# Two-layer transformer trunk with gated linear attention, forgetting attention and feed-forward

A Trainium2 kernel in Tile, and a series of changes to it. Each change is traced through the code, then its result is given.

The kernel keeps the residual stream in four SBUF tiles `x` and runs a gated linear attention layer, a forgetting attention layer and a feed-forward block after each. Activations are held as high and low float32r parts in `bufA` and `bufB`, built from couples with one slot per tag, and TensorE multiplies them by weights that stream through the rings `raws`, `his` and `los`. Some chunk pairs use precomputed sums so that seven products replace eight, and some of these sums borrow the slots of idle couples. `preparing` squares and transposes each finished quarter of `x`, sends it to a `far` tile in DRAM with `far_away`, brings it back with `land` and splits it into chunks with `take`. Tile orders all accesses by recorded dependencies and slot releases, while `issue_after` only places instructions behind others on one engine.

## The inputs

The reference program's inputs, by name, type and shape:

~~~text
x: float32 [1, 256, 2048]
mem: float32 [1, 256, 2048]
norm_mix: float32 [2, 2048]
norm_ffn: float32 [2, 2048]
norm_mem: float32 [2048]
norm_final: float32 [2048]
mem_w_kv: float32 [2, 2048, 1024]
gla_w_in: float32 [1, 2048, 5648]
gla_w_gate_up: float32 [1, 16, 1024]
gla_b_gate: float32 [1, 1024]
gla_norm: float32 [1, 1536]
gla_w_out: float32 [1, 2048, 2048]
fox_kv_norm: float32 [2048]
fox_w_kv: float32 [2048, 3084]
fox_b_f: float32 [12]
fox_w_in: float32 [1, 2048, 2048]
fox_w_out: float32 [1, 2048, 2048]
ffn_w_up: float32 [2, 2048, 11264]
ffn_conv_w: float32 [2, 3, 11264]
ffn_conv_b: float32 [2, 11264]
ffn_w_down: float32 [2, 5632, 2048]
~~~

## The kernel

This version passes the check below. Parts that the changes do not touch are left out, as marked.

~~~python
import functools
import math
from contextlib import ExitStack, nullcontext
import numpy as np
import concourse.bacc as bacc
import concourse.bass as bass
import concourse.tile as tile
from concourse import mybir
from concourse._compat import with_exitstack
from concourse.bass_utils import run_bass_kernel_spmd
F32 = mybir.dt.float32
F32R = mybir.dt.float32r
I32 = mybir.dt.int32
AF = mybir.ActivationFunctionType
ALU = mybir.AluOpType
PSUM = bass.MemoryType.PSUM
P = 128
T = 256
D = 2048
KC = D // P
HID = 5632
EPS = 1e-6
GLA_H, DK, DV = 4, 256, 384
FOX_H, HD = 12, 128
MEM_H = 4
RANK = 16
TAU = 16.0
BIG = 1e30
PARTS = ((0, 16), (16, 28), (28, 44))
RING = 16
SEVEN_UP = (6,)
SEVEN_DOWN = {4: 0, 10: 1, 20: 0, 34: 1}
SEVEN_MORE = 11
MORE_IN = (1, 2, 5, 6, 7, 8, 9, 10)
SCRATCH = 2048
SLOTS = 5
RAW_GUESTS = 3
PUT_OFF = {16: 21}
FIRST_DOWN = (10,)
UP_STEPS = ({6: 6}, {4: 6, 9: 11}, {1: 2, 5: 6, 10: 11}, {5: 6, 10: 11})
THIRD, THIRD_IN = 2, (5, 8)
LATER_IN = (2, 10)
LEVELS = (64, 16, 4)
VERSIONS = ((0, 48), (48, 32), (80, 16))
NVER = 96
NUNIT = 1024
AHEAD = 300
WARM = 7
FV_PARTS = ((0, 376), (376, 764), (764, 1152), (1152, 1536))
G_Q, G_K, G_V = 0, 1024, 2048
G_R = G_V + GLA_H * DV
G_OG = G_R + RANK
G_MQ = G_OG + GLA_H * DV
F_K, F_V, F_L = 0, 1536, 3072
# ... lines 55 to 57 left out
    def fm(key, w, c0, kcs=full):
        out.append((key, w, kcs, [(c0, 256)], 4))
    def tm(key, w, c0, n, kcs=full, more=()):
        out.append((key, w, kcs, [(c0, n), *more], 2))
# ... lines 62 to 76 left out
    def ffn(l):
        for p, (lo, hi) in enumerate(PARTS):
            for j in range(lo, hi, 4):
                cols = [(c + (j + i) * P, 2 * P) for i in (0, 2) for c in (0, HID)]
                out.append((("up", l, j), ("ffn_w_up", l), full, cols, 1))
            last = p == len(PARTS) - 1
            for f in (0, 2):
                if f and last:
                    break
                out.append((("down", l, p, f), ("ffn_w_down", l), list(range(lo, hi)), [(f * 512, 1024)], 1))
            for f in (2, 3) if last else ():
                tm(("down", l, p, f), ("ffn_w_down", l), f * 512, 512, list(range(lo, hi)))
# ... lines 89 to 114 left out
_GAINS = ("mix0", "mix1", "ffn0", "ffn1", "mem", "kv")
C_GAIN = {g: i * KC for i, g in enumerate(_GAINS)}
G_N = len(_GAINS) * KC
C_GN = 0
C_BG = C_GN + 12
C_BF = C_BG + 8
C_N = C_BF + 1
M_ID, M_FOX, M_SCAN, M_LVL = 0, 128, 384, 640
M_EYE = M_LVL + NVER * len(LEVELS)
M_N = M_EYE + 64
@with_exitstack
def _trunk(ctx: ExitStack, tc: tile.TileContext, xt, xtok, memt, wp, wgu, gns, gfin, cnv, par, msk, out):
    nc = tc.nc
    where, _ = _layout()
    V, S, TE = nc.vector, nc.scalar, nc.tensor
    const = ctx.enter_context(tc.tile_pool(name="const", bufs=1))
    wpool = ctx.enter_context(tc.tile_pool(name="wpool", bufs=4))
    rear = ctx.enter_context(tc.tile_pool(name="rear", bufs=1, side="right"))
    x = [rear.tile([P, 2, 512], F32, name=f"x{f}") for f in range(4)]
    sm = ctx.enter_context(tc.tile_pool(name="small", bufs=2))
    sm.tile([P, 16], F32, name="even", tag="even", bufs=1)
    pacc = ctx.enter_context(tc.tile_pool(name="pacc", bufs=4, space=PSUM))
    dram = ctx.enter_context(tc.tile_pool(name="turnd", bufs=1, space=bass.MemoryType.DRAM))
    pwork = ctx.enter_context(tc.tile_pool(name="pwork", bufs=1, space=PSUM))
    gains = const.tile([P, G_N], F32, name="gains")
    couples = {}
    def place(buf, i, dtype=F32R):
        k = i // 2
        if i % 2 == 0:
            couples[buf, k] = const.tile([P, 2, 2, T], dtype, name=f"{buf}{k}", tag=f"{buf}{k}")
        return couples[buf, k][:, i % 2]
    bufA, bufB = [[place(t, i) for i in range(KC)] for t in "AB"]
    mk = [const.tile([P, MEM_H, T], F32, name=f"mk{l}", tag=f"mk{l}") for l in range(2)]
    mv = [const.tile([P, 2, MEM_H * HD], F32, name=f"mv{l}", tag=f"mv{l}") for l in range(2)]
    mask = const.tile([P, M_SCAN], F32, name="mask")
    onesr = const.tile([P, P], F32R, name="onesr")
    part = const.tile([P, P], F32, name="part")[:, :C_N]
# ... lines 152 to 155 left out
    def gain(name, i):
        c = C_GAIN[name] + i
        return gains[:, c : c + 1]
    with tc.high_priority(offset=2 * AHEAD):
        V.memset(bufB[KC - 1].bitcast(F32), 0.0)
        warm = pwork.tile([P, 512], F32, name="ps_o", tag="o", bufs=1)
# ... lines 162 to 164 left out
    class Ring:
        def __init__(self, home):
            self.slots, self.coming = [home[:, i * NUNIT : (i + 1) * NUNIT] for i in range(SLOTS)], []
        def take(self):
            self.slots.append(self.slots.pop(0))
            return self.slots[-1]
        def join(self):
            self.slots[:0] = self.coming
            del self.coming[:]
        def leave(self, guests):
            self.slots[:] = [s for s in self.slots if not any(s is g for g in guests)]
    raws = Ring(rear.tile([P, SLOTS * NUNIT], F32, name="raw"))
    his, los = [Ring(wpool.tile([P, SLOTS * NUNIT], F32R, name=name, tag=name, bufs=1)) for name in ("whi", "wlo")]
    scratch = [sm]
    parked = []
    def work(tag, bufs=1):
        return pwork.tile([P, 512], F32, name="ps_" + tag, tag=tag, bufs=bufs)
# ... lines 182 to 219 left out
    def proj_fm(key, src, evac, between=None):
        panels_fm([key], src, [evac], [(0, 0, 0), (0, 1, 0), (0, 0, 1), (0, 1, 1), (0, 2, 1), (0, 3, 1), (0, 2, 0),
                                       (0, 3, 0)], between)
    def panels_fm(keys, src, evacs, turns, between=None):
        units = [where[key] for key in keys]
        acc = [[work("s", 2) if p == 1 else pacc.tile([P, 512], F32, name="acc", tag="acc") for _ in range(2)]
# ... lines 226 to 248 left out
    def whole(a):
        t = scratch[0].tile([P, T], F32, name="part1", tag="part1", bufs=2)
        S.activation(t, a[:, T:], AF.Copy)
        r = scratch[0].tile([P, T], F32, name="wholes", tag="wholes", bufs=2)
        V.tensor_tensor(r, a[:, :T], t, ALU.add)
        return r
    def proj_tm(key, src, evac, spare=None, first=None):
# ... lines 256 to 258 left out
        acc = [pacc.tile([P, 512], F32, name="acc", tag="acc") for _ in range(2)]
# ... lines 260 to 286 left out
    def panel_tm(key, src, evac, second=False):
# ... lines 288 to 293 left out
        def step(i):
            if i == 0:
                acc.extend(work("s", 2) if second else pacc.tile([P, 512], F32, name="acc", tag="acc")
# ... lines 297 to 312 left out
    def rows_tm(key, src, evac):
# ... lines 314 to 319 left out
        def step(i, blocks=(0, 1), hold=None):
            if not acc:
                acc.extend(pacc.tile([P, 512], F32, name="acc", tag="acc") for _ in range(2))
# ... lines 323 to 343 left out
    def pair_steps(units, src, sums, flip, pool, early, late, at_step):
# ... lines 345 to 363 left out
        def mm(name, x, w, last):
            if name not in bank:
                tag, bufs = tags[name]
                bank[name] = (pacc.tile([P, 512], F32, name="acc", tag="acc") if tag == "acc" else work(tag, bufs))
# ... lines 368 to 370 left out
        def tok(k, b):
            return [src[k][:, part, b * P : (b + 1) * P] for part in range(2)]
        def three(name, x, w, last=False):
            for i, (a, b) in enumerate(((0, 0), (1, 0), (0, 1))):
                r = mm(name, x[a], w[b], last and i == 2)
            return r
        places = (("p2", 0, 0), ("p4", 1, 0), ("p3", 0, 1), ("x", 1, 1))
        for k in plan:
# ... lines 379 to 424 left out
            yield k
    def token_sums(r, dst):
        t = r.rearrange("p s (b n) -> p s b n", b=2)
        a11, a21, a12, a22 = (t[:, s, b] for s in range(2) for b in range(2))
# ... lines 429 to 433 left out
    def run(step, hooks={}, count=8):
        for u in range(count):
            step(u)
            hooks.get(u, int)()
# ... lines 438 to 443 left out
    def add_to(f):
        return lambda b, a: V.tensor_tensor(x[f][:, b, :], x[f][:, b, :], a, ALU.add)
    def turned(pool, bank, width, col, parts=False):
        t = pool.tile([P, T], F32, name="narrow", tag="tmp", bufs=5)
        nc.gpsimd.memset(t, 0.0)
        def take(b, a):
            o = [t[:, b * P + i : b * P + i + width] for i in (0, 32, 64)]
            if not parts:
                S.activation(o[0], a, AF.Copy, scale=col[:, b : b + 1])
                return
            for i in range(2):
                S.activation(o[i].bitcast(F32R), a, AF.Copy, scale=col[:, b : b + 1])
            V.scalar_tensor_tensor(o[2], a, col[:, b : b + 1], o[0], ALU.mult, ALU.subtract)
        def turn():
            for b in range(2):
                bs = slice(b * P, (b + 1) * P)
                TE.transpose(bank[:, bs], t[:, bs], ident)
            return bank[:, :T]
        return take, turn
    def split(dst, i, src, g=None, alone=False):
        hi, lo = dst[i][:, 0, :], dst[i][:, 1, :]
        if g is None:
            S.activation(hi, src, AF.Copy)
            V.tensor_tensor(lo, src, hi.bitcast(F32), ALU.subtract)
        else:
# ... lines 469 to 472 left out
            V.scalar_tensor_tensor(lo, src, g, hi.bitcast(F32), ALU.mult, ALU.subtract)
    def split_turned(dst, i, z, name):
        g = gain(name, i)
        hi, lo = (dst[i][:, part, :].rearrange("p (b q j) -> p b q j", b=2, q=4) for part in range(2))
        src = z[:, :, i % 4].rearrange("p q b j -> p b q j")
        S.activation(hi, src, AF.Copy, scale=g)
        for b in range(2):
            V.scalar_tensor_tensor(lo[:, b], src[:, b], g, hi[:, b].bitcast(F32), ALU.mult, ALU.subtract)
    class Norm:
        def __init__(self, n, tag="x"):
            self.n, self.tag = n, tag
            self.acc = self.y = self.r = None
        def add(self, src):
            sq = sm.tile([P, T], F32, name="sq", tag="sq", bufs=2)
            S.activation(sq, src, AF.Square)
            if self.acc is None:
                self.acc = sq
            else:
                acc = scratch[0].tile([P, T], F32, name="ssq", tag="ssq", bufs=2)
                V.tensor_tensor(acc, self.acc, sq, ALU.add)
                self.acc = acc
        def mean(self):
# ... lines 495 to 498 left out
            v = sm.tile([P, 2], F32, name="nv", tag="nv")
            V.tensor_scalar(v, ps[:, 0 : P + 1 : P], 1.0 / self.n, EPS, ALU.mult, ALU.add)
            return v
        def newton(self, y, v, times):
            t = sm.tile(list(y.shape), F32, name="nt", tag="nt" + str(y.shape[1]))
# ... lines 504 to 508 left out
        def col(self):
            if self.y is None:
                v = self.mean()
                if self.tag == "o":
                    self.y = sm.tile([P, 2], F32, name="ny", tag="nyo")
# ... lines 514 to 517 left out
                i1 = sm.tile([P, 2], I32, name="ni", tag="ni")
                V.tensor_scalar(i1, v.bitcast(I32), 1, None, ALU.arith_shift_right)
                self.y = sm.tile([P, 2], F32, name="ny", tag="ny" + self.tag)
# ... lines 521 to 523 left out
        def row(self):
            if self.r is None:
                y = self.col()
                y2 = [sm.tile([P, 2, 1], F32R, name=f"y{i}", tag=f"y{i}") for i in range(2)]
# ... lines 528 to 530 left out
                for i, yi in enumerate(y2):
                    dg = sm.tile([P, 2, P], F32R, name="dg", tag="sq", bufs=2)
# ... lines 533 to 535 left out
                self.r = (scratch[0] if self.tag == "x" else sm).tile([P, T], F32, name="row", tag="row" + self.tag, bufs=1)
                self.made = S.activation(self.r, pr[:, :T], AF.Copy)
            return self.r
    class StreamNorm(Norm):
        def __init__(self):
            super().__init__(D)
            self.sums = sm.tile([P, 2, 8], F32, name="sums", tag="sums")
        def add(self, f, b):
            for i in range(2):
                sq = sm.tile([P, T], F32, name="sq", tag="sq", bufs=2)
                S.activation(sq, x[f][:, b, i * T : (i + 1) * T], AF.Square,
                             accum_out=self.sums[:, b, 2 * f + i : 2 * f + i + 1])
        def mean(self):
            s = sm.tile([P, 2], F32, name="nm", tag="nm")
            V.tensor_reduce(s, self.sums, axis=mybir.AxisListType.X, op=ALU.add)
            v = sm.tile([P, 2], F32, name="nv", tag="nv")
            V.tensor_scalar(v, s, 1.0 / D, EPS, ALU.mult, ALU.add)
            return v
    def move(dst, src, on_act=lambda q, c: False):
        for q in range(4):
            for c in range(4):
                (nc.scalar if on_act(q, c) else nc.sync).dma_start(
                    dst[32 * c : 32 * (c + 1), q], src[32 * q : 32 * (q + 1), c])
    def far_away(pool, src, n, queue=nc.sync):
        far = pool.tile([P, 4 * T], F32, name="far", tag="far", bufs=3)
        sent.append(queue.dma_start(far[:, : 4 * n], src[:, : 4 * n]))
        blocks = far[:, : 4 * n].rearrange("(q i) (c n) -> c i q n", q=4, c=4)
        def back(dst):
            for c in range(4):
                last_one = queue.dma_start(dst[32 * c : 32 * (c + 1), : 4 * n].rearrange("i (q n) -> i q n", q=4), blocks[c])
            sent.append(last_one)
        return back
    def move_far(pool, dst, src, n):
        far_away(pool, src, n)(dst)
    def flat(t):
        return t.rearrange("p c k b j -> p (c k b j)")
    def blocks_of(t):
        return t.rearrange("p (c k b j) -> p c k b j", c=4, k=4, b=2)
    def by_run(t):
        return t.rearrange("p (b q j) -> p q b j", b=2, j=32)
    def turn_out(y, done):
        def evac(b, a):
            with tc.high_priority(offset=AHEAD):
                V.transpose(y[:, :, :, b, :], a.rearrange("p (k c i) -> p c k i", c=4, i=32))
            if b:
                done(far_away(dram, flat(y), T))
        return evac
    def some(q, c):
        return c == 1 or c == 3 and q < 2
    def halves(dst, src):
        S.activation(dst[0], src, AF.Copy)
        V.tensor_tensor(dst[1], src, dst[0].bitcast(F32), ALU.subtract)
# ... lines 588 to 593 left out
    def in_parts(out, lhs, rhs, first=True, last=True):
        for i, (a, b) in enumerate(((0, 0), (0, 1), (1, 0))):
            TE.matmul(out, lhs[a], rhs[b], start=first and i == 0, stop=last and i == 2)
    def mem_softmax(pool, kv, q, hd, b):
        ps = work("s", 2)
        in_parts(ps[:, :T], [t[:, b * P : (b + 1) * P] for t in q], [t[:, hd % 2, :] for t in kv[hd // 2]])
        mn = sm.tile([P, 1], F32, name="mn", tag="mn", bufs=4)
        V.tensor_reduce(mn, ps[:, :T], axis=mybir.AxisListType.X, op=ALU.min)
        p = pool.tile([P, T], F32, name="p", tag="tmp", bufs=5)
        rs = sm.tile([P, 1], F32, name="rs", tag="rs", bufs=4)
# ... lines 604 to 606 left out
    def shares(p, rsum):
        rc = sm.tile([P, 1], F32, name="rc", tag="rc", bufs=4)
        V.reciprocal(rc, rsum)
        V.tensor_scalar(p, p, rc, None, ALU.mult)
# ... lines 611 to 616 left out
    def mem_scores(pool, kv, q, hd, y):
        q2 = [pool.tile([P, T], F32R, name="mqp", tag="tmp", bufs=5) for _ in range(2)]
# ... lines 619 to 622 left out
    def by_blocks(t):
        return t.rearrange("p (q h k b j) -> p q h k b j", q=4, h=2, k=2, b=2)
    def split_blocks(dst, i, ps):
        hi, lo = (dst[i][:, part, :].rearrange("p (b q j) -> p b q j", b=2, q=4) for part in range(2))
        src = ps.rearrange("p (q b j) -> p b q j", q=4, b=2)
        S.activation(hi, src, AF.Copy)
        V.tensor_tensor(lo, src, hi.bitcast(F32), ALU.subtract)
    def mem_values(pool, kv, pair, z, dst):
        for hd in range(2 * pair, 2 * pair + 2):
            pts = [pool.tile([P, 512], F32R, name="pts", tag="ed", bufs=2) for _ in range(2)]
# ... lines 633 to 637 left out
    with tc.tile_pool(name="load", bufs=1) as lp:
        mraw = [lp.tile([P, KC + 4 * T], F32, name=f"mt{i}") for i in range(4)]
# ... lines 640 to 651 left out
            def chunk(i):
                for c in ((i,) if u < 3 else range(2)):
                    split(bufA, 2 * u + c, mt[g][:, 2 * half + c, :], mraw[0][:, 2 * u + c : 2 * u + c + 1],
                          u == c == 0)
            def second_chunk():
                if u:
                    s = slice(at + T, at + 2 * T)
                    nc.sync.dma_start(mraw[g][:, s], memt[g, :, s])
# ... lines 660 to 664 left out
        def mv_out(l):
            return lambda b, a: S.activation(mv[l][:, b, :], a, AF.Copy, scale=nrm.col()[:, b : b + 1])
        sq, acc = [lp.tile([P, 4, T], F32, name=n) for n in ("sq4", "ssq4")]
# ... lines 668 to 688 left out
        xf = [lp.tile([P, T], F32, name=f"xf{i}") for i in range(KC)]
# ... lines 690 to 719 left out
    def gla(nx):
        h, mix = bufB, bufA
        with tc.tile_pool(name="near", bufs=1) as near, tc.tile_pool(name="gla", bufs=1) as gp:
            scratch[0] = gp
            gmask = gp.tile([P, 5 * P], F32, name="gmask")[:, : M_N - M_SCAN]
# ... lines 725 to 730 left out
            glr = gp.tile([P, T], F32R, name="glr")
            def values(hd):
                return near.tile([P, 2, DV], F32, name="gv", tag="gv", bufs=2)
# ... lines 734 to 740 left out
            later = gp.tile([P, 9, T], F32, name="later")
# ... lines 742 to 747 left out
            def gates(hd):
                bc = gp.tile([P, 2, T], F32, name="bc", tag="bc", bufs=2)
                raw = gp.tile([P, DK], F32, name="wgraw", tag="wgraw")
                nc.sync.dma_start(raw, wgu[hd])
                wg = gp.tile([P, DK], F32R, name="wg", tag="wg")
                S.activation(wg, raw, AF.Copy)
                V.tensor_tensor(wg[32:64], raw[32:64], wg[32:64].bitcast(F32), ALU.subtract)
                for c in range(2):
# ... lines 756 to 759 left out
                    e = gp.tile([P, T], F32, name="ge", tag="tmp", bufs=5)
# ... lines 761 to 763 left out
                    mz = gp.tile([P, T], F32, name="gm", tag="tmp", bufs=5)
# ... lines 765 to 769 left out
            qrow = gp.tile([P, T], F32, name="qrow")
            count = [0]
            away = []
            def turning(key):
                y, z = spare[2 * (count[0] % 2) :][:2]
                count[0] += 1
                return panel_tm(key, h, turn_out(y, lambda back: away.append((back, z))))
            def back():
# ... lines 778 to 780 left out
                return z
            def scaled(dst, z, k, row):
                V.tensor_tensor(by_run(dst), z[:, :, k], by_run(row), ALU.mult)
            ys = [const.tile([P, MEM_H * T], F32, name=f"y{i}", tag=tag) for i, tag in enumerate(("mk0", "mv0"))]
            zs = [later[:, 4 * i : 4 * i + 4].rearrange("p a t -> p (a t)") for i in range(2)]
            mem_away = []
            def mem_pair(z, j):
                for k in range(2 * j, 2 * j + 2):
                    q = gp.tile([P, T], F32, name="mq", tag="tmp", bufs=5)
# ... lines 790 to 793 left out
            def mem_back(j):
                with tc.issue_after(loads[-1].ins):
                    mem_away[j](zs[j])
            def mem_out(j):
                with tc.issue_after(lows[-1].ins):
                    mem_values(gp, kv, j, by_blocks(zs[j]), mix)
# ... lines 800 to 808 left out
            lent = const.tile([P, MEM_H, T], F32, name="att", tag="mk0").rearrange("p f t -> p (f t)")
# ... lines 810 to 812 left out
            gdd0 = const.tile([P, 2, MEM_H * HD], F32, name="gdd0", tag="mv0").rearrange("p b n -> p (b n)")
            gdd0 = gdd0[:, : 8 * NVER].rearrange("p (a n) -> p a n", n=NVER)
            def operands(hd):
                q, k, bc = qs[hd], ks_of[hd], bcs[hd]
                e1 = gp.tile([P, 2, T], F32, name="ge1", tag="ed", bufs=2)
                d1 = gp.tile([P, 2, T], F32, name="gd1", tag="ed", bufs=2)
                q1, k1 = gq1, gk1
                et = sm.tile([P, 2, 2], F32, name="get", tag="get")
# ... lines 821 to 834 left out
                for li, B in enumerate(LEVELS):
                    H = B // 4
                    dd = near.tile([P, 8, NVER], F32, name="gdd", tag="gdd", bufs=2) if li else gdd0
# ... lines 838 to 843 left out
                    if H > 1:
                        kt = ks[li % 2]
                        de = gp.tile([P, 2, T], F32, name="gde", tag="ed", bufs=2)
# ... lines 847 to 858 left out
            def core(hd):
# ... lines 860 to 897 left out
                for li, B in enumerate(LEVELS):
                    H = B // 4
# ... lines 900 to 930 left out
            def gate(z, j):
                with tc.issue_after(lows[-1].ins):
                    for k in range(4):
                        i = 4 * j + k
                        mix[i] = place("A", i)
                        g = gp.tile([P, T], F32, name="gate", tag="tmp", bufs=5)
# ... lines 937 to 943 left out
            def take_qk(hd):
                with tc.issue_after(lows[-1].ins):
                    qk = near.tile([P, 4, T], F32, name="gqk", tag="gqk", bufs=2)
# ... lines 947 to 951 left out
                def evac(b, a):
                    if b == 0:
                        vs_of[hd] = values(hd)
                    S.activation(vs_of[hd][:, b, :], a, AF.Copy, scale=nx.col()[:, b : b + 1])
                return panel_tm(("gv", hd), h, evac)
            def steps(*fs):
                return lambda: [f() for f in fs]
            def get():
                z.append(back())
            P_ = functools.partial
# ... lines 962 to 972 left out
            def again(f):
                with tc.issue_after(loads[-1].ins):
                    nc.sync.dma_start(x[f], xtok[f])
            kept = [const.tile([P, 4, 4, 2, 32], F32, name="turn", tag=t) for t in ("mk0", "mv0")]
# ... lines 977 to 981 left out
    def fox(nx, vt, stash):
        hk, hq, mix = bufB, bufA, bufB
        with (
            tc.tile_pool(name="fnear", bufs=1) as near,
            tc.tile_pool(name="fox", bufs=1) as fp,
            tc.tile_pool(name="foxd", bufs=1, space=bass.MemoryType.DRAM) as dp,
        ):
            scratch[0] = fp
            cdram = dp.tile([FOX_H, T], F32, name="cdram")
            kt = fp.tile([P, FOX_H, T], F32, name="fkt")
            spare = [const.tile([P, 4, 4, 2, 32], F32, name="fky", tag=t) for t in ("mk0", "mv0")]
            last = blocks_of(kt[:, 8:].rearrange("p h t -> p (h t)"))
            open_ = []
            def fk(j):
                y, z = (spare[0], spare[1]) if j == 0 else (last, spare[0 if j == 1 else 1])
                return panel_tm(("fk", j), hk, turn_out(y, lambda back: open_.append((j, back, z))), j == 1)
# ... lines 998 to 1004 left out
            def query_input(i):
                with tc.issue_after(casts[-1].ins):
                    split_turned(hq, i, (*stash, spare[1])[i // 4], "mix1")
# ... lines 1008 to 1014 left out
            cs = fp.tile([P, T], F32, name="fc")
            cc = fp.tile([P, 2, 64], F32, name="fcc")[:, :, :FOX_H]
            take, turn = turned(fp, work("s", 2), FOX_H, nx.col())
            def forget():
                fl = turn()
                bias = part[:, C_BF : C_BF + 1]
                e = fp.tile([P, T], F32, name="fe", tag="tmp", bufs=5)
# ... lines 1022 to 1024 left out
                mz = fp.tile([P, T], F32, name="fm", tag="tmp", bufs=5)
# ... lines 1026 to 1032 left out
            for j, (lo, hi) in enumerate(FV_PARTS):
# ... lines 1034 to 1040 left out
                for u in range(8):
# ... lines 1042 to 1044 left out
                    if (j, u) == (1, 3):
                        for t, tag, far in ((mk, "mk1", parked[0]), (mv, "mv1", parked[1])):
                            t[1] = const.tile(list(t[1].shape), F32, name=tag + "again", tag=tag)
# ... lines 1048 to 1052 left out
            ys = [const.tile([P, MEM_H * T], F32, name=f"y{l}", tag=f"mk{l}") for l in range(2)]
            zs = [const.tile([P, MEM_H * T], F32, name=f"z{l}", tag=f"mv{l}") for l in range(2)]
            zs.append(near.tile([P, 6 * P], F32, name="z2"))
            PAIRS, BEHIND = 8, 3
            def narrow(t):
                return t[:, : 6 * P].rearrange("p (q h n j) -> p q h n j", q=4, h=2, n=3)
            def values(pair):
                z = zs[pair % 3]
                if pair < 2:
                    mem_values(fp, kv, pair, by_blocks(z), mix)
                    return
                z = narrow(z)
                for hd in range(2 * pair - 4, 2 * pair - 2):
                    zh = z[:, :, hd % 2]
                    po = work("o")
                    hs = slice(hd * HD, (hd + 1) * HD)
                    TE.matmul(po[:, :T], vt[:, 0, hs], zh[:, :, :2, :].rearrange("p q n j -> p q (n j)"),
                              start=True, stop=False)
                    TE.matmul(po[:, :T].rearrange("p (q n j) -> p q n j", q=4, n=2)[:, :, 1, :], vt[:, 1, hs],
                              zh[:, :, 2, :], start=False, stop=True)
                    if hd < 8:
                        mix[hd] = place("B", hd)
                    split_blocks(mix, hd, po[:, :T])
            def take(pair, head):
                def evac(c, a):
                    if c == 0 and pair >= BEHIND:
                        values(pair - BEHIND)
                    head(c, a)
                    if c:
                        move_far(dp, zs[pair % 3], ys[pair % 2], T if pair < 2 else 6 * 32)
                proj_fm(("mq", 1, pair) if pair < 2 else ("fq", pair - 2), hq, evac)
            def mem_head(pair):
                def head(c, a):
                    q = fp.tile([P, T], F32, name="mq", tag="tmp", bufs=5)
                    held.append(V.scalar_tensor_tensor(q, whole(a), -(HD ** -0.5), nx.row(), ALU.mult, ALU.mult))
                    mem_scores(fp, kv, q, 2 * pair + c, by_blocks(ys[pair % 2]))
# ... lines 1089 to 1093 left out
            def attend(hd, q):
                pb = fp.tile([P, T], F32, name="cb", tag="cb", bufs=3)
                nc.sync.dma_start(pb, cdram[hd : hd + 1, :].to_broadcast([P, T]))
                dm = fp.tile([P, 3 * P], F32, name="dm", tag="dm", bufs=2)
# ... lines 1098 to 1106 left out
                for b in range(2):
                    n = (b + 1) * P
                    s = slice(b * P, b * P + n)
                    lg = fp.tile([P, T], F32, name="lg", tag="tmp", bufs=5)
                    mn = sm.tile([P, 1], F32, name="mn", tag="mn", bufs=4)
                    V.tensor_tensor_reduce(lg[:, :n], ps[:, s], dm[:, s], 1.0, 3e38, ALU.add, ALU.min, mn)
                    rs = sm.tile([P, 1], F32, name="rs", tag="rs", bufs=4)
# ... lines 1114 to 1117 left out
            def head_of(pair):
                def head(c, a):
                    q = near.tile([P, T], F32, name="fq", tag="fq", bufs=3)
                    V.scalar_tensor_tensor(q, whole(a), -(HD ** -0.5), nx.row(), ALU.mult, ALU.mult)
                    attend(2 * pair - 4 + c, q)
# ... lines 1123 to 1131 left out
            def spot(i):
                return kt[:, 2 * i : 2 * i + 2, :].rearrange("p a t -> p (a t)")
# ... lines 1134 to 1138 left out
            out_sums[4] = const.tile([P, 2, 4, P], F32R, name="osum", tag="A4")
            out_sums[6] = const.tile([P, 2, 4, P], F32R, name="osum", tag="A5")
# ... lines 1141 to 1147 left out
            return out_sums
    def down_pair(l, p, f, src, sums, flip, pool, temps, then=None, at_step=None):
        def early(bank):
            t = [temps(i) for i in range(4)]
# ... lines 1152 to 1156 left out
            for (b, h), part in zip(((0, 0), (0, 1), (1, 0), (1, 1)), t):
                nc.gpsimd.dma_start(x[f + h][:, b, :], part, accum_op=ALU.add)
        def late(b, h, a):
            if then is None:
                t = temps(2 * b + h)
# ... lines 1162 to 1168 left out
        return pair_steps(where["down", l, p, f], src, sums, flip, pool, early, late, at_step or {k: k for k in sums})
    def out_pair(key, src, sums, flip, temps, at_step, then=None):
        f = key[2]
        def early(bank):
            t = [temps(i) for i in range(4)]
            S.activation(t[0], bank["p1"], AF.Copy)
            V.tensor_tensor(t[1], bank["p6"], t[0], ALU.add)
            V.tensor_tensor(t[2], bank["p7"], t[1], ALU.add)
            V.tensor_tensor(t[3], bank["p5"], t[2], ALU.add)
            V.tensor_tensor(t[1], bank["p5"], t[1], ALU.add)
            for (b, h), part in zip(((0, 0), (0, 1), (1, 0), (1, 1)), t):
                add_to(f + h)(b, part)
        def late(b, h, a):
            add_to(f + h)(b, a)
            if then is not None:
                then(f + h, b)
        return pair_steps(where[key], src, sums, flip, None, early, late, at_step)
    def add_out(key, src, then=None, spare=None, last=None, first=0, hooks=None, late=1):
        def evac_of(f):
            def evac(b, a):
                add_to(f)(b, a)
                if then is not None:
                    then(f, b)
# ... lines 1192 to 1206 left out
    def ffn(l, nx, h, m, more, ys, zs, landing, then, pool, temps, last=None, spare=None):
        with tc.tile_pool(name=f"ffn{l}", bufs=1) as fp:
            def held(name, i):
                return pool.tile([P, 2, 4, P], F32R, name=name, tag=f"{name}{i}")
            up_sums = {k: held("usum", k) for k in (*SEVEN_UP, SEVEN_MORE)}
            rooms = {i: held("dsum", i) for i in range(2)}
            guest = pool.tile([P, RAW_GUESTS * NUNIT], F32, name="raw2")
# ... lines 1214 to 1216 left out
            cw = fp.tile([P, 4 * 88], F32, name="cw")
            nc.sync.dma_start(cw, cnv[l])
            taps = [fp.tile([P, 2, 2, T + i], F32, name=f"tap{i}") for i in range(3)]
# ... lines 1220 to 1230 left out
            def add_tap(n):
                with tc.issue_after(lows[-1].ins):
                    V.tensor_tensor(taps[0], taps[0], taps[n][:, :, :, :T], ALU.add)
            def silu():
                t = taps[0][:, :, 0, :]
                with tc.issue_after(casts[-1].ins):
                    S.activation(t, t, AF.Silu)
# ... lines 1238 to 1249 left out
            def input_sums(k):
                r = temps(3).rearrange("p (s t) -> p s t", s=2)
                for s in range(2):
                    V.tensor_tensor(r[:, s, :], h[k + s][:, 0, :].bitcast(F32), h[k + s][:, 1, :].bitcast(F32), ALU.add)
                token_sums(r, up_sums[k])
            def scale(b):
                return nx.col()[:, b : b + 1]
            def turn(j, wait):
                count[0] += 1
                slot = count[0] % 2
                y, z = ys[slot], zs[slot]
                def evac(b, a):
                    with tc.high_priority(offset=AHEAD):
                        turned_last[0] = V.transpose(y[:, :, :, b, :], a.rearrange("p (k c i) -> p c k i", c=4, i=32))
                    if b:
                        away = far_away(dram, flat(y), T, nc.gpsimd)
                        back = lambda: away(flat(z))
                        steps = [(0.5, lambda s=s, c=c, i=i: tap_of(j, s, c, i, slot)) for n in ((1, 2), (0,))
                                 for s in range(2) for c in range(2) for i in n]
                        steps += [(1.0, lambda: add_tap(1)), (1.0, lambda: add_tap(2)), (0.5, silu),
                                  (1.0, lambda: gated(j, 0)), (0.7, lambda: gated(j, 1))]
                        returns.append((clock[0] + 3, slot, back, [(clock[0] + wait, *step) for step in steps]))
                return evac
# ... lines 1273 to 1286 left out
            def up_pair(j):
# ... lines 1288 to 1291 left out
                def early(bank):
                    u.update({(b, h_): temps(2 * b + h_) for b in range(2) for h_ in range(2)})
                    S.activation(u[0, 1], bank["p1"], AF.Copy)
                    S.activation(u[0, 0], bank["p1"], AF.Copy, scale=scale(0))
# ... lines 1296 to 1299 left out
                    for b, h_ in ((0, 1), (1, 0), (1, 1)):
                        S.activation(u[b, h_], u[b, h_], AF.Copy, scale=scale(b))
                def late(b, h_, a):
                    with tc.issue_after(turned_last[0].ins) if h_ and not b else nullcontext():
                        V.scalar_tensor_tensor(u[b, h_], a, scale(b), u[b, h_], ALU.mult, ALU.add)
                    turns[h_](b, u[b, h_])
                at_step = UP_STEPS[second + (j // 4 in THIRD_IN) + 2 * (j // 4 in LATER_IN)]
                return pair_steps(where["up", l, j], h, {k: up_sums[k] for k in at_step.values()}, count[2] % 2, pool, early, late, at_step)
            def first(k):
                {4 if l else 2: lambda: nx.land(landing[0]), 5 if l else 3: nx.take, 8: nx.col,
                 9: lambda: nx.land(landing[1]), 11: nx.take}.get(k, int)()
                if k == 13:
                    input_sums(SEVEN_MORE)
                tick(0)
            def drive(steps, share=1.45):
                for k in steps:
                    tick(share if k >= 0 else 0.0)
            def drive_up(j):
                drive(up_pair(j), 1.7 if j // 4 in MORE_IN else 1.45)
# ... lines 1319 to 1323 left out
            for p, (lo, hi) in enumerate(PARTS[:-1]):
# ... lines 1325 to 1328 left out
                for f in (0, 2):
                    count[2] += 1
                    steps = down_pair(l, p, f, src, {c - lo: t for c, t in sums.items() if p < 2 and not f or (c in FIRST_DOWN) == (f == 0)}, count[2] % 2, pool,
                                      temps, at_step=None if f else {5: 4} if p else {5: 4, 10: 10})
                    if f and not p:
                        for _ in range(3):
                            next(steps)
                            tick(1.45)
                        up_sums[THIRD] = held("dsum", 1)
                        input_sums(THIRD)
                    drive(steps)
                sums.clear()
            lo, hi = PARTS[-1]
            while done < hi:
# ... lines 1343 to 1345 left out
            src = [couples[m, c % RING // 2][:, c % 2] for c in range(lo, hi)]
            wide = down_pair(l, p, 0, src, {c - lo: t for c, t in sums.items()}, 0, pool, temps, then)
            def third(b, a):
                add_to(2)(b, a)
                then(2, b)
            if l:
                f2, f3 = [rows_tm(("down", l, p, f), src, evac) for f, evac in ((2, third), (3, last))]
            else:
                for f, tag in enumerate((f"usum{SEVEN_UP[0]}", f"usum{SEVEN_MORE}", "dsum0", "dsum1")):
                    then.rooms[f] = lambda tag=tag: pool.tile([P, 4, 4, 2, 32], F32, name="tblk", tag=tag)
                f2 = panel_tm(("down", l, p, 2), src, third)
                f3 = panel_tm(("down", l, p, 3), src, lambda b, a: (add_to(3)(b, a), then(3, b)))
            last_pair = hi - lo - 4
            for _ in range(last_pair):
                tick(2.4 if next(wide) >= 0 else 0.0)
            getattr(then, "begin", int)()
            for u in range(3):
                f2(u)
                tick(2.4)
            for _ in wide:
                tick(2.4)
            assert not waiting and not returns
# ... lines 1368 to 1375 left out
            else:
                hooks = {(2, 3): then.land, (2, 5): then.land, (2, 7): then.take, (3, 1): then.take, (3, 2): then.land,
                         (3, 5): then.take}
                for f, step, at in ((2, f2, 3), (3, f3, 0)):
                    for u in range(at, 8):
# ... lines 1381 to 1384 left out
    def preparing(name, dst, pool, far, kept=None, tag="blk", queue=nc.sync):
        n = StreamNorm()
        blocks, rooms, turned_blocks = {}, {}, []
        away, landed = [], []
        def land(z=None):
            f, back = away.pop(0)
            if z is None:
                z = pool.tile([P, 4, 4, 2, 32], F32, name="turn", tag="turn", bufs=2) if kept is None else kept[f]
            with tc.issue_after((loads if queue is nc.sync else sent)[-1].ins):
                back(flat(z))
            landed.append((f, z))
        def take():
            f, z = landed.pop(0)
            with tc.issue_after(casts[-1].ins):
                for k in range(4):
                    split_turned(dst, 4 * f + k, z, name)
        def then(f, b):
            n.add(f, b)
            with tc.high_priority(offset=AHEAD):
                if b == 0:
                    blocks[f] = rooms[f]() if f in rooms else pool.tile([P, 4, 4, 2, 32], F32, name="blk", tag=tag, bufs=2)
                y = blocks[f]
                turned_blocks.append(V.transpose(y[:, :, :, b, :],
                                                 x[f][:, b, :].rearrange("p (k c i) -> p c k i", c=4, i=32)))
                if b:
                    with tc.issue_after(sent[-1].ins) if queue is nc.gpsimd else nullcontext():
                        away.append((f, far_away(far, flat(y), T, queue)))
        n.rooms = then.rooms = rooms
        then.turned = turned_blocks
        n.land = then.land = land
        n.take = then.take = take
        return n, then
    n = gla(nx)
    with tc.tile_pool(name="stash", bufs=1) as st:
        vt = st.tile([P, 2, FOX_H * HD], F32, name="fvt")
        turned3 = vt.rearrange("p b t -> p (b t)").rearrange("p (f q k b j) -> p f q k b j", f=3, q=4, k=4, b=2)
        turned3 = [turned3[:, f] for f in range(3)]
        with tc.tile_pool(name="turn1", bufs=1) as tp:
            n2, then = preparing("kv", bufB, tp, dram, turned3, "raw2", nc.gpsimd)
            ys = [const.tile([P, 4, 4, 2, 32], F32, name="yu", tag=tag) for tag in ("mk0", "mv0")]
            fixed = [vt.rearrange("p b t -> p (b t)")[:, 2048 + 512 * i : 2560 + 512 * i] for i in range(2)]
            def temps(i):
                return fixed[i] if i < 2 else tp.tile([P, 512], F32, name="temp", tag=f"temp{i}")
            more = []
            for t, tag in ((mk, "mk1"), (mv, "mv1")):
                parked.append(dram.tile([P, 4 * T], F32, name="park" + tag, tag="park" + tag, bufs=1))
                nc.gpsimd.dma_start(parked[-1], t[1].rearrange("p a b -> p (a b)"))
                more.append(const.tile([P, NUNIT], F32R, name="more" + tag, tag=tag))
            ffn(0, n, bufB, "A", more, ys, turned3, ys, then, tp, temps)
        sums = fox(n2, vt, turned3)
    with tc.tile_pool(name="turn2", bufs=1) as tp:
        n, then = preparing("ffn1", bufA, tp, dram)
        for f in range(2):
            for b in range(2):
                then(f, b)
        late = list(range(12, 16)) + list(range(12))
        wide = out_pair(("wo", 1, 2), [bufB[c] for c in late], sums, False,
                        lambda i: tp.tile([P, 512], F32, name="temp", tag=f"temp{i}"), {5: 4, 10: 6}, then)
        for k in wide:
            if k >= 12:
                (then.take if k % 2 else then.land)()
        for i in range(8, 12):
            bufA[i] = place("A", i)
    fin = StreamNorm()
    with tc.tile_pool(name="store", bufs=1) as op:
        gf = []
        free = list(range(8))
        def spare():
            return place("A", free.pop(0)).rearrange("p a t -> p (a t)")
        def begin():
            for f in range(4):
                gf.append(place("A", 12 + f, F32).rearrange("p a t -> p (a t)"))
                nc.sync.dma_start(gf[f], gfin[:, f * 512 : (f + 1) * 512].to_broadcast([P, 512]))
        def temps(i):
            return op.tile([P, 512], F32, name="temp", tag=f"temp{i}")
        junk = sm.tile([P, 1], F32, name="junk", tag="root")
        def then(f, b):
            fin.add(f, b)
            if f == 0 and b == 0:
                S.activation(junk, fin.sums[:, 0, 0:1], AF.Sqrt)
            V.tensor_tensor(x[f][:, b, :], x[f][:, b, :], gf[f], ALU.mult)
        def last(b, a):
            part = sm.tile([P, 1], F32, name="fp", tag="fp")
            V.tensor_reduce(part, fin.sums[:, b, :6], axis=mybir.AxisListType.X, op=ALU.add)
            V.tensor_scalar(part, part, 1.0 / D, EPS, ALU.mult, ALU.add)
            v = sm.tile([P, 2], F32, name="fv", tag="fv")
            for i in range(2):
                s = slice(i * T, (i + 1) * T)
                V.tensor_tensor(x[3][:, b, s], x[3][:, b, s], a[:, s], ALU.add)
                sq = sm.tile([P, T], F32, name="sq", tag="sq", bufs=2)
                S.activation(sq, x[3][:, b, s], AF.Square, accum_out=fin.sums[:, b, 6 + i : 7 + i])
            for i in range(2):
                V.scalar_tensor_tensor(v[:, i : i + 1], fin.sums[:, b, 6 + i : 7 + i], 1.0 / D,
                                       v[:, 0:1] if i else part, ALU.mult, ALU.add)
            v = v[:, 1:2]
            r = sm.tile([P, 1], F32, name="root", tag="root")
            S.activation(r, v, AF.Sqrt)
            V.reciprocal(r, r)
            c = sm.tile([P, 1], F32, name="fc", tag="fc")
            V.scalar_tensor_tensor(c, v, r, r, ALU.mult, ALU.mult)
            V.tensor_scalar(c, c, -0.5, 1.5, ALU.mult, ALU.add)
            rc = sm.tile([P, 1], F32, name="frc", tag="frc")
            for f, lo, hi in ((0, 0, T), (1, 0, 512), (0, T, 512), (2, 0, 512), (3, 0, 512)):
# ... lines 1488 to 1495 left out
                else:
                    V.scalar_tensor_tensor(t, t, rc, gf[3], ALU.mult, ALU.mult)
                (nc.scalar if f == 1 else nc.sync).dma_start(out[b, :, f * 512 + lo : f * 512 + hi], t)
        ys, zs = ([const.tile([P, 4, 4, 2, 32], F32, name="yzu", tag=f"{t}{i}") for i in range(2)] for t in ("mk", "mv"))
        then.begin, then.rooms = begin, None
        more = [op.tile([P, NUNIT], F32R, name=f"more{i}") for i in range(2)]
        ffn(1, n, bufA, "B", more, ys, zs, zs, then, op, temps, last, spare)
def _constants():
    m = np.zeros((P, M_N), np.float32)
# ... lines 1505 to 1515 left out
def _chunked(v):
    return np.asarray(v, np.float32).reshape(-1, P).T
def kernel(**inputs):
# ... lines 1519 to 1521 left out
    for key, (name, idx), kcs, cols, per in _panels():
        w = a[name] if idx is None else a[name][idx]
        w3 = w.reshape(-1, P, w.shape[1])
        blk = np.concatenate([w3[kcs, :, c0 : c0 + n] for c0, n in cols], axis=2)
        for u, (off, ks, n) in enumerate(where[key]):
            piece = blk[u * per : u * per + len(ks)].transpose(1, 0, 2)
            wp[off : off + piece.size] = piece.reshape(-1)
    par = np.zeros((P, C_N), np.float32)
# ... lines 1530 to 1556 left out
    }
    nc = bacc.Bacc("TRN2", target_bir_lowering=False, num_devices=1, dynamic_dma_scratch_size=SCRATCH)
    aps = [nc.dram_tensor(n, v.shape, mybir.dt.from_np(v.dtype), kind="ExternalInput").ap()
           for n, v in arrays.items()]
    aps.append(nc.dram_tensor("out", (2, P, D), F32, kind="ExternalOutput").ap())
# ... lines 1562 to 1567 left out
~~~

## The check

Each version is built for the chip and then run in the instruction-level simulator with its race detector on. The run must end, and the outputs must be finite and agree with the reference within bounds. A version can fail by a data race (a PSUM bank conflict among them), a semaphore race, a deadlock, NaN or inf, wrong values, a read of memory that it has not written, or a refusal by the build. The simulator fills memory that was never written with NaN and refuses most reads of bytes that still belong to an earlier tile. Tile gives a tile its slot at its first write; tiles of one tag take their slots in the order in which the code first writes them, while other ready work may be reordered; a deadlock over slots is found when the kernel is built.

## Change 1, to the kernel above

~~~diff
--- before.py
+++ after.py
@@ -1306,7 +1306,7 @@
                 at_step = UP_STEPS[second + (j // 4 in THIRD_IN) + 2 * (j // 4 in LATER_IN)]
                 return pair_steps(where["up", l, j], h, {k: up_sums[k] for k in at_step.values()}, count[2] % 2, pool, early, late, at_step)
             def first(k):
-                {4 if l else 2: lambda: nx.land(landing[0]), 5 if l else 3: nx.take, 8: nx.col,
+                {2: lambda: nx.land(landing[0]), 5 if l else 3: nx.take, 8: nx.col,
                  9: lambda: nx.land(landing[1]), 11: nx.take}.get(k, int)()
                 if k == 13:
                     input_sums(SEVEN_MORE)
@@ -1382,7 +1382,7 @@
                         hooks.get((f, u), int)()
             for ring, lent in ((raws, guests), (his, more[:1]), (los, more[1:])):
                 ring.leave(lent)
-    def preparing(name, dst, pool, far, kept=None, tag="blk", queue=nc.sync):
+    def preparing(name, dst, pool, far, kept=None, tag="blk", queue=nc.sync, renewed=()):
         n = StreamNorm()
         blocks, rooms, turned_blocks = {}, {}, []
         away, landed = [], []
@@ -1395,6 +1395,9 @@
             landed.append((f, z))
         def take():
             f, z = landed.pop(0)
+            if f in renewed:
+                for k in range(4 * f, 4 * f + 4):
+                    dst[k] = place("A", k)
             with tc.issue_after(casts[-1].ins):
                 for k in range(4):
                     split_turned(dst, 4 * f + k, z, name)
@@ -1432,21 +1435,22 @@
                 more.append(const.tile([P, NUNIT], F32R, name="more" + tag, tag=tag))
             ffn(0, n, bufB, "A", more, ys, turned3, ys, then, tp, temps)
         sums = fox(n2, vt, turned3)
-    with tc.tile_pool(name="turn2", bufs=1) as tp:
-        n, then = preparing("ffn1", bufA, tp, dram)
+    with tc.tile_pool(name="store", bufs=1) as op:
+        def temps(i):
+            return op.tile([P, 512], F32, name="temp", tag=f"temp{i}")
+        ys, zs = ([const.tile([P, 4, 4, 2, 32], F32, name="yzu", tag=f"{t}{i}") for i in range(2)] for t in ("mk", "mv"))
+        n, then = preparing("ffn1", bufA, op, dram, ys, queue=nc.gpsimd, renewed=(2,))
+        for f in range(4):
+            then.rooms[f] = lambda f=f: op.tile([P, 4, 4, 2, 32], F32, name="blk", tag=f"dsum{f % 2}")
         for f in range(2):
             for b in range(2):
                 then(f, b)
         late = list(range(12, 16)) + list(range(12))
-        wide = out_pair(("wo", 1, 2), [bufB[c] for c in late], sums, False,
-                        lambda i: tp.tile([P, 512], F32, name="temp", tag=f"temp{i}"), {5: 4, 10: 6}, then)
+        wide = out_pair(("wo", 1, 2), [bufB[c] for c in late], sums, False, temps, {3: 4, 8: 6}, then)
         for k in wide:
             if k >= 12:
                 (then.take if k % 2 else then.land)()
-        for i in range(8, 12):
-            bufA[i] = place("A", i)
-    fin = StreamNorm()
-    with tc.tile_pool(name="store", bufs=1) as op:
+        fin = StreamNorm()
         gf = []
         free = list(range(8))
         def spare():
@@ -1455,8 +1459,6 @@
             for f in range(4):
                 gf.append(place("A", 12 + f, F32).rearrange("p a t -> p (a t)"))
                 nc.sync.dma_start(gf[f], gfin[:, f * 512 : (f + 1) * 512].to_broadcast([P, 512]))
-        def temps(i):
-            return op.tile([P, 512], F32, name="temp", tag=f"temp{i}")
         junk = sm.tile([P, 1], F32, name="junk", tag="root")
         def then(f, b):
             fin.add(f, b)
@@ -1496,7 +1498,6 @@
                 else:
                     V.scalar_tensor_tensor(t, t, rc, gf[3], ALU.mult, ALU.mult)
                 (nc.scalar if f == 1 else nc.sync).dma_start(out[b, :, f * 512 + lo : f * 512 + hi], t)
-        ys, zs = ([const.tile([P, 4, 4, 2, 32], F32, name="yzu", tag=f"{t}{i}") for i in range(2)] for t in ("mk", "mv"))
         then.begin, then.rooms = begin, None
         more = [op.tile([P, NUNIT], F32R, name=f"more{i}") for i in range(2)]
         ffn(1, n, bufA, "B", more, ys, zs, zs, then, op, temps, last, spare)
~~~

The second feed-forward layer's norm preparation moves from pool `turn2` into `store`, using the gpsimd queue, `ys` landings, `dsum` block tags, earlier sum steps and an earlier landing, with `bufA[8:12]` placed anew in `take`. Two things are to be checked: whether `A4` and `A5` pass from `out_sums` to the new couples without a cyclic wait, and whether the `dsum` blocks are fully sent before those slots are rewritten.

`out_sums[4]` and `out_sums[6]` use the single slots of `A4` and `A5`, and `wide` reads them at steps 3 and 8. Meanwhile `bufA[8:12]` still names the couples that `fox` used as `hq`. The `take` calls at k = 13 and 15 pop f = 0 and 1 and write only `bufA[0:8]`, and `wide` multiplies `bufB`, so the old couples end with `fox`. f = 2 is popped at key 5 of `first`, where `dst[k] = place("A", k)` precedes `split_turned`. Key 5 and `UP_STEPS` are untouched and `tok` looks up `src[k]` when called, so chunks 8 to 11 come from the new couples, whose slots wait for nothing later than the reads of `out_sums` in `wide`. No circle arises.

On `dsum0` the first writes are block 0, block 2, then `held("dsum", 0)`; on `dsum1` they are block 1, block 3, then the sum. Each block has three accessors: `V.transpose` for b = 0 and 1, and one send of 1024 columns. `back` reads only the DRAM copy. A slot is released after all three, so every block is sent before its slot is rewritten.

Verdict: it passes the check.

Result: the version passed the check.

## Change 2, on top of change 1

~~~diff
--- before.py
+++ after.py
@@ -1435,13 +1435,14 @@
                 more.append(const.tile([P, NUNIT], F32R, name="more" + tag, tag=tag))
             ffn(0, n, bufB, "A", more, ys, turned3, ys, then, tp, temps)
         sums = fox(n2, vt, turned3)
+    fin = StreamNorm()
     with tc.tile_pool(name="store", bufs=1) as op:
         def temps(i):
             return op.tile([P, 512], F32, name="temp", tag=f"temp{i}")
         ys, zs = ([const.tile([P, 4, 4, 2, 32], F32, name="yzu", tag=f"{t}{i}") for i in range(2)] for t in ("mk", "mv"))
-        n, then = preparing("ffn1", bufA, op, dram, ys, queue=nc.gpsimd, renewed=(2,))
+        n, then = preparing("ffn1", bufA, op, dram, ys, queue=nc.gpsimd, renewed=(2, 3))
         for f in range(4):
-            then.rooms[f] = lambda f=f: op.tile([P, 4, 4, 2, 32], F32, name="blk", tag=f"dsum{f % 2}")
+            then.rooms[f] = lambda f=f: const.tile([P, 4, 4, 2, 32], F32, name="blk", tag=f"A{6 + f % 2}")
         for f in range(2):
             for b in range(2):
                 then(f, b)
@@ -1450,7 +1451,6 @@
         for k in wide:
             if k >= 12:
                 (then.take if k % 2 else then.land)()
-        fin = StreamNorm()
         gf = []
         free = list(range(8))
         def spare():
~~~

The transposed blocks move from the `dsum` tags of `store` to the `A6` and `A7` tags of `const`, `take` also places `bufA[12:16]` anew, and `fin` is made before `n`. Two things are to be checked: whether each `A6` or `A7` tile is finished with before the next tile of that tag is first written, and whether `fin.sums` and `n.sums` get their `sums` slots without a cyclic wait.

Under `A6` the first writes come in this order: the block of f = 0, the block of f = 2, the couple for chunks 12 and 13, then the `gf` couple of `begin`. `A7` has f = 1, f = 3, chunks 14 and 15, then `gf`. The old couples were read as `hq` in `fox`; `wide` reads `bufB`, and the `take` calls for f = 0, 1, 2 write only `bufA[0:12]`, so the first blocks get their slots. A block ends with two transposes and one `far_away` send. The new couples are first written by `take` at key 11, which reads `zs[1]`; that came back from the send of block 3, and block 2 was landed at key 2. Every wait therefore points to earlier work.

`sums` has two slots, from `sm`. The only tile call in `StreamNorm()` is `sm.tile`, which claims no slot. `n.sums` is first written in `then(0, 0)` and read by `mean` through `nx.col` in the `early` of `up_pair(0)`; `fin.sums` is first written by `fin.add` in the last down panels. `n2.sums` was already reduced in `fox`. Making `fin` earlier leaves the order of first writes n, then fin, and neither waits for the other's later work.

Verdict: it passes the check.

Result: the version passed the check.

## Change 3, on top of change 2

~~~diff
--- before.py
+++ after.py
@@ -1306,7 +1306,7 @@
                 at_step = UP_STEPS[second + (j // 4 in THIRD_IN) + 2 * (j // 4 in LATER_IN)]
                 return pair_steps(where["up", l, j], h, {k: up_sums[k] for k in at_step.values()}, count[2] % 2, pool, early, late, at_step)
             def first(k):
-                {2: lambda: nx.land(landing[0]), 5 if l else 3: nx.take, 8: nx.col,
+                {2: lambda: nx.land(landing[0]), 6 if l else 3: nx.take, 8: nx.col,
                  9: lambda: nx.land(landing[1]), 11: nx.take}.get(k, int)()
                 if k == 13:
                     input_sums(SEVEN_MORE)
@@ -1382,7 +1382,7 @@
                         hooks.get((f, u), int)()
             for ring, lent in ((raws, guests), (his, more[:1]), (los, more[1:])):
                 ring.leave(lent)
-    def preparing(name, dst, pool, far, kept=None, tag="blk", queue=nc.sync, renewed=()):
+    def preparing(name, dst, pool, far, kept=None, tag="blk", queue=nc.sync):
         n = StreamNorm()
         blocks, rooms, turned_blocks = {}, {}, []
         away, landed = [], []
@@ -1395,9 +1395,6 @@
             landed.append((f, z))
         def take():
             f, z = landed.pop(0)
-            if f in renewed:
-                for k in range(4 * f, 4 * f + 4):
-                    dst[k] = place("A", k)
             with tc.issue_after(casts[-1].ins):
                 for k in range(4):
                     split_turned(dst, 4 * f + k, z, name)
@@ -1440,7 +1437,7 @@
         def temps(i):
             return op.tile([P, 512], F32, name="temp", tag=f"temp{i}")
         ys, zs = ([const.tile([P, 4, 4, 2, 32], F32, name="yzu", tag=f"{t}{i}") for i in range(2)] for t in ("mk", "mv"))
-        n, then = preparing("ffn1", bufA, op, dram, ys, queue=nc.gpsimd, renewed=(2, 3))
+        n, then = preparing("ffn1", bufA, op, dram, ys, queue=nc.gpsimd)
         for f in range(4):
             then.rooms[f] = lambda f=f: const.tile([P, 4, 4, 2, 32], F32, name="blk", tag=f"A{6 + f % 2}")
         for f in range(2):
@@ -1451,6 +1448,7 @@
         for k in wide:
             if k >= 12:
                 (then.take if k % 2 else then.land)()
+        fin = StreamNorm()
         gf = []
         free = list(range(8))
         def spare():
~~~

The `renewed` argument and its `place` calls are removed from `preparing`, `fin` is made a second time, after the `wide` loop, and the key of the second layer's first `nx.take` in `first` changes from 5 to 6. Two things are to be checked: whether `take` fills `bufA[8:12]` before the first matmul that reads it, and whether the tiles in `bufA[8:16]` validly hold `A4` to `A7` when `take` writes them.

Key 5 and the later keys of `first` lie inside `ffn(1, ...)`, after `wide` has been traced. Whichever key is used, `take` for f = 2 writes whatever tiles `bufA[8:12]` names, so the step number does not choose the tile.

With the `place` calls gone, those names are the couples that `query_input` filled in `fox`. `A4` has one slot, and `out_sums[4]` must be first written there before `wide` uses it at step 3. The old `A4` couple is released only after its last accessors, which now include the f = 2 `take`. That `take` needs block 2 back from DRAM, block 2 needs `add_to(2)` in `late` of `wide`, and `wide` needs `out_sums[4]`. The circle is closed on one slot; `A5` and `out_sums[6]` at step 8 repeat it.

The block of f = 0 meets the same condition on `A6`: its transpose waits for the old couple of `bufA[12:14]`, which the up panels of `ffn(1, ...)` still read, and those panels also read the chunks that come from this block. The build finds that none of these tiles can ever obtain its slot.

Verdict: it deadlocks.

Result: the version deadlocked.

~~~text
DeadlockException: Deadlock detected!
Tile osum_11706 (needed by I-11834, InstActivation from kernel.py::586) is waiting for a slot of tag 'A4' of pool 'const' (bufs=1); all of that tag's slots are held by A4_3607.
Tile osum_11707 (needed by I-11882, InstActivation from kernel.py::586) is waiting for a slot of tag 'A5' of pool 'const' (bufs=1); all of that tag's slots are held by A5_3620.
Tile blk_12038 (needed by I-12039, InstStreamTranspose from kernel.py::1407) is waiting for a slot of tag 'A6' of pool 'const' (bufs=1); all of that tag's slots are held by A6_87.
If the tiles on a line above must be live at the same time, raise bufs= for their tag or give some of them another tag.
  line 1561, in kernel: with tile.TileContext(nc, schedule_with_timeline_sim=True) as tc:
~~~

## Change 4, on top of change 2

~~~diff
--- before.py
+++ after.py
@@ -1440,7 +1440,7 @@
         def temps(i):
             return op.tile([P, 512], F32, name="temp", tag=f"temp{i}")
         ys, zs = ([const.tile([P, 4, 4, 2, 32], F32, name="yzu", tag=f"{t}{i}") for i in range(2)] for t in ("mk", "mv"))
-        n, then = preparing("ffn1", bufA, op, dram, ys, queue=nc.gpsimd, renewed=(2, 3))
+        n, then = preparing("ffn1", bufA, op, dram, ys, renewed=(2, 3))
         for f in range(4):
             then.rooms[f] = lambda f=f: const.tile([P, 4, 4, 2, 32], F32, name="blk", tag=f"A{6 + f % 2}")
         for f in range(2):
~~~

The `queue=nc.gpsimd` argument is dropped from the `preparing` call for `ffn1`, so its block transfers go out on `nc.sync` and its landings are issued after `loads[-1]`. Two things are to be checked: whether the load ahead of each landing can complete without the `bufA` chunks that landing supplies, and whether the sends and returns of the blocks keep an order that both queues can follow.

`land` now puts its four returns behind `loads[-1].ins` on `nc.sync`. A weight load fills a slice of `raws`, which is cut from the tile `raw` and, inside `ffn`, from `guest`, so it waits for earlier accesses to that slice, and recorded dependencies point to instructions traced before it. At k = 12 and 14 of `wide` none of those reads the new f = 0 or 1 chunks, whose readers are in `ffn`. At key 2 none of those reads the f = 2 chunks: their readers follow `take` at key 5. At key 9 none reads the f = 3 chunks, whose readers follow `take` at key 11. Each load can finish without the landing behind it.

f = 0 is returned by `land` at k = 12, f = 1 at k = 14, f = 2 at key 2 and f = 3 at key 9. The first up panel then makes two sends on `nc.gpsimd`. The accumulators that the panel hands to `late` need chunks 12 to 15, hence key 11, and the sends are made from `late`, so all returns are traced before the panel's sends. Of these sends, a return needs only the data of its own block's send, on its own queue, and the gpsimd sends wait for those returns through the chunks that the panel reads; no wait runs the other way.

Verdict: it passes the check.

Result: the version passed the check.

## Change 5, on top of change 2

~~~diff
--- before.py
+++ after.py
@@ -1382,7 +1382,7 @@
                         hooks.get((f, u), int)()
             for ring, lent in ((raws, guests), (his, more[:1]), (los, more[1:])):
                 ring.leave(lent)
-    def preparing(name, dst, pool, far, kept=None, tag="blk", queue=nc.sync, renewed=()):
+    def preparing(name, dst, pool, far, kept=None, tag="blk", queue=nc.sync):
         n = StreamNorm()
         blocks, rooms, turned_blocks = {}, {}, []
         away, landed = [], []
@@ -1395,9 +1395,6 @@
             landed.append((f, z))
         def take():
             f, z = landed.pop(0)
-            if f in renewed:
-                for k in range(4 * f, 4 * f + 4):
-                    dst[k] = place("A", k)
             with tc.issue_after(casts[-1].ins):
                 for k in range(4):
                     split_turned(dst, 4 * f + k, z, name)
@@ -1440,7 +1437,7 @@
         def temps(i):
             return op.tile([P, 512], F32, name="temp", tag=f"temp{i}")
         ys, zs = ([const.tile([P, 4, 4, 2, 32], F32, name="yzu", tag=f"{t}{i}") for i in range(2)] for t in ("mk", "mv"))
-        n, then = preparing("ffn1", bufA, op, dram, ys, queue=nc.gpsimd, renewed=(2, 3))
+        n, then = preparing("ffn1", bufA, op, dram, ys, queue=nc.gpsimd)
         for f in range(4):
             then.rooms[f] = lambda f=f: const.tile([P, 4, 4, 2, 32], F32, name="blk", tag=f"A{6 + f % 2}")
         for f in range(2):
@@ -1451,6 +1448,8 @@
         for k in wide:
             if k >= 12:
                 (then.take if k % 2 else then.land)()
+        for i in range(8, 16):
+            bufA[i] = place("A", i)
         gf = []
         free = list(range(8))
         def spare():
~~~

The `renewed` argument and its `place` calls leave `preparing`, and a loop after the `wide` steps places `bufA[8]` through `bufA[15]` anew. Two things are to be checked: whether every `take` that writes `bufA[8:16]` runs after that loop and before the chunks are read, and whether the `blk` tiles under `A6` and `A7` are fully sent before the new couples are first written.

`dst` in `preparing` is the list `bufA` itself, and `split_turned` looks up `dst[i]` when it runs. Inside `wide`, `take` runs at k = 13 and 15 for f = 0 and 1 and writes `bufA[0:8]` alone. The new loop follows, and only then does `ffn` run `take` at key 5 for chunks 8 to 11 and key 11 for 12 to 15, so both write the new couples. The version it starts from renews these couples in the same two calls, immediately before writing them; neither the keys nor `UP_STEPS` move, so the panel reads keep their places behind those writes.

The loop only calls `place`, whose `const.tile` takes no slot. Under `A6` the first writes remain block 0, block 2, chunks 12 and 13; under `A7`, block 1, block 3, chunks 14 and 15. Each block is used by two `V.transpose` calls and one `far_away` send. Blocks 2 and 3 are landed at keys 2 and 9 from those sends, ahead of the writes at key 11, and the slot is released only after the send. The new couples' slots under `A4` and `A5` wait for the accesses of `out_sums`, the last of which are reads in `wide`, all traced before the loop.

Verdict: it passes the check.

Result: the version passed the check.
